# A change to a kernel

A Trainium2 kernel in Tile for eight cores. Each change is traced through the code before it is run; then its result is given, and at the end why.

## The inputs

From the reference program:

~~~python
D_MODEL = 1024
BATCH = 1
SEQ = 1024
DEPTH = 1
CONV_CH = D_MODEL
CONV_K = 31
HEAD_DIM = 128
N_HEADS = D_MODEL // HEAD_DIM
DELTA_W = N_HEADS * HEAD_DIM
SHORT_CONV = 5
N_DIR = 2
CHUNK = 64
D_FF = -(-8 * D_MODEL // (3 * 256)) * 256
PLE_DIM = 256
NORM_EPS = 1e-6
LN_EPS = 1e-5
IN_SIZES = (CONV_CH, CONV_CH, DELTA_W, DELTA_W, DELTA_W, DELTA_W,
            N_DIR * N_HEADS, N_DIR * N_HEADS, D_MODEL, D_MODEL)
IN_TOTAL = sum(IN_SIZES)
kernel_name = "hybrid_conformer_gdn_parallel_block"
_drawn_inputs = setup_float32
def setup_float32(seed: int = 0) -> dict:
    key = jax.random.key(0)
    ks = jax.random.split(key, 32)
    f32 = jnp.float32
    def nrm(k, shape, fan_in):
        return jax.random.normal(k, shape, f32) * (fan_in ** -0.5)
    def gain(k, shape):
        return 1.0 + 0.05 * jax.random.normal(k, shape, f32)
    def small(k, shape):
        return 0.01 * jax.random.normal(k, shape, f32)
    a_log = jnp.log(jax.random.uniform(ks[10], (DEPTH, N_DIR, N_HEADS), f32, 1.0, 16.0))
    dt = jnp.exp(jax.random.uniform(ks[11], (DEPTH, N_DIR, N_HEADS), f32,
                                    float(np.log(1e-3)), float(np.log(1e-1))))
    dt_bias = dt + jnp.log(-jnp.expm1(-dt))
    return {
        "x": jax.random.normal(ks[0], (BATCH, SEQ, D_MODEL), f32),
        "p": jax.random.normal(ks[1], (DEPTH, BATCH, SEQ, PLE_DIM), f32),
        "g_mix": gain(ks[2], (DEPTH, D_MODEL)),
        "w_in": nrm(ks[3], (DEPTH, D_MODEL, IN_TOTAL), D_MODEL),
        "conv_dw_w": nrm(ks[4], (DEPTH, CONV_K, CONV_CH), CONV_K),
        "conv_dw_b": small(ks[5], (DEPTH, CONV_CH)),
        "conv_ln_g": gain(ks[6], (DEPTH, CONV_CH)),
        "conv_ln_b": small(ks[7], (DEPTH, CONV_CH)),
        "w_conv_out": nrm(ks[8], (DEPTH, CONV_CH, D_MODEL), CONV_CH),
        "qkv_conv_w": nrm(ks[9], (DEPTH, SHORT_CONV, 3 * DELTA_W), SHORT_CONV),
        "a_log": a_log,
        "dt_bias": dt_bias,
        "delta_norm_g": gain(ks[12], (DEPTH, HEAD_DIM)),
        "w_delta_out": nrm(ks[13], (DEPTH, DELTA_W, D_MODEL), DELTA_W),
        "w_o": nrm(ks[14], (DEPTH, D_MODEL, D_MODEL), D_MODEL),
        "g_ffn": gain(ks[15], (DEPTH, D_MODEL)),
        "w_gate_up": nrm(ks[16], (DEPTH, D_MODEL, 2 * D_FF), D_MODEL),
        "w_down": nrm(ks[17], (DEPTH, D_FF, D_MODEL), D_FF),
        "g_pl": gain(ks[18], (DEPTH, D_MODEL)),
        "w_pl_gate": nrm(ks[19], (DEPTH, D_MODEL, D_MODEL), D_MODEL),
        "w_pl_proj": nrm(ks[20], (DEPTH, PLE_DIM, D_MODEL), PLE_DIM),
        "g_pl_proj": gain(ks[21], (DEPTH, D_MODEL)),
        "g_final": gain(ks[22], (D_MODEL,)),
    }
def setup_float32(seed=0):
    import zlib
    import numpy as np
    out = dict(_drawn_inputs(seed))
    spreads = {}
    factors = {'conv_dw_b': 8.0,
     'conv_ln_g': 2.96,
     'conv_ln_b': 28.544,
     'delta_norm_g': 4.071,
     'g_pl': 25.42,
     'g_pl_proj': 9.307,
     'g_ffn': 2.696}
    for name, (base, spread) in spreads.items():
        noise = np.random.default_rng([zlib.crc32(name.encode()), seed]).standard_normal(out[name].shape)
        drawn = base * np.exp(spread * noise) if base else spread * noise
        out[name] = __import__('jax').numpy.asarray(drawn.astype(out[name].dtype))
    for name, factor in factors.items():
        out[name] = (out[name] * factor).astype(out[name].dtype)
    return out
def setup_inputs():
    return {k: jnp.asarray(v).astype(jnp.bfloat16) for k, v in setup_float32(0).items()}
~~~

## The kernel

This version passes the check below. Parts that the changes do not touch are left out, as marked.

~~~python
import random
from contextlib import ExitStack
from concourse import mybir, bass
from concourse.libnrt import PhysicalAddress, get_dma_mask_from_physical, logical_to_physical_core_id
from concourse.masks import make_identity
BF = mybir.dt.bfloat16
F32 = mybir.dt.float32
I32 = mybir.dt.int32
A = mybir.AluOpType
ACTF = mybir.ActivationFunctionType
R = ("core_a", "core_b", "hbm")
def input_shard_spec():
    return {
        "conv_dw_w": (None, None, R),
        "conv_dw_b": (None, R),
        "a_log": (None, None, R),
        "dt_bias": (None, None, R),
        "p": (None, None, R, None),
    }
KB = 1024
LIVES = {}
def _life(names, size, a, b):
    for n in names.split():
        LIVES[n] = (size, a, b)
# ... lines 25 to 79 left out
_life("gfin", 2 * KB, 0, 12)
_life("xr2", 4 * KB, 9, 12)
_life("sqs", 4 * KB, 9, 11)
_life("identf rdg", 512, 9, 9)
_life("rB", 512, 10, 10)
_life("h2", 2 * KB, 9, 10)
_life("hb", 2 * KB, 9, 11)
_life("h3", 2 * KB, 11, 12)
_life("hh", 22 * 256, 10, 11)
_life("sg", 3 * KB, 10, 10)
# ... lines 90 to 158 left out
WEND = [8] * 4 + [9] * 2 + [10] * 11 + [11] * 6 + [12] * 2
WSTART = []
BUDGET = 192 * KB
LIMIT = 372 * KB // 2
def _starts():
    use = [sum(v[0] for v in LIVES.values() if v[1] <= p <= v[2]) for p in range(14)]
    lo = 2
    for i in range(25):
        while lo < WEND[i] and any(use[p] + 8 * KB > LIMIT for p in range(lo, WEND[i] + 1)):
            lo += 1
        WSTART.append(lo)
        for p in range(lo, WEND[i] + 1):
            use[p] += 8 * KB
        LIVES[f"w{i}"] = (8 * KB, lo, WEND[i])
_starts()
def _place():
    rnd = random.Random(1)
    for attempt in range(400):
        key = {n: (v[0] * (1 + v[2] - v[1])) * (1.0 if attempt == 0 else rnd.uniform(0.3, 1.7)) for n, v in LIVES.items()}
        done, off, top = [], {}, 0
        for n in sorted(LIVES, key=lambda n: (-key[n], n)):
# ... lines 180 to 183 left out
            for lo, hi in busy:
                if lo - o >= sz:
                    break
                o = max(o, hi)
            done.append((o, sz, a, b))
            off[n] = o
            top = max(top, o + sz)
# ... lines 191 to 193 left out
class ActSets:
    def __init__(self, tc):
        self.tc, self.nc = tc, tc.nc
        self.prev_load = None
        self.cur = []
    def _dep(self, later, earlier):
        self.tc.add_manual_dep(
            later.ins, earlier.ins.name,
            mybir.DependencyInfo(mybir.DependencyClass.NoSync, mybir.DependencyReason.DATA),
            reason="activation table order")
    def switch(self, name):
        ld = self.nc.scalar.preload_act_table_set(name)
        for i in self.cur:
            self._dep(ld, i)
        if self.prev_load is not None and not self.cur:
            self._dep(ld, self.prev_load)
        self.prev_load = ld
        self.cur = []
    def __call__(self, out, in_, func, **kw):
        i = self.nc.scalar.activation(out=out, in_=in_, func=func, **kw)
        if self.prev_load is not None:
            self._dep(i, self.prev_load)
        self.cur.append(i)
        return i
def kernel(tc, ins, outs):
# ... lines 219 to 222 left out
    LNEXP, SILU = "natural_log_exp_and_others", "silu_and_others"
# ... lines 224 to 227 left out
    with es:
        const = es.enter_context(tc.sbuf_pool(name="const", bufs=1))
        ps = es.enter_context(tc.psum_pool(name="ps", bufs=6))
        big = es.enter_context(tc.sbuf_pool(name="big", bufs=1))
        offs = _place()
        def T(name, shape, dt, bufs=1):
            if name in offs:
                return big.tile(shape, dt, name=name, tag=name, bufs=bufs, offset=offs[name])
            return const.tile(shape, dt, name=name, tag=name, bufs=bufs)
        def bank(dt=F32, tag="g", shape=None):
            return ps.tile(shape or [128, 512], dt, tag=tag, bufs={"g": 5, "f": 2, "s": 1}[tag], name=tag)
# ... lines 239 to 244 left out
        def seg(off, name):
            t = T(name, [128, 8, 128], BF)
            sp.dma_start(out=t[:], in_=wi[:, bass.ds(pid * 128 + off, 128)].rearrange("(k p) c -> p k c", p=128))
            return t
# ... lines 249 to 274 left out
        H = [slice(0, 512), slice(512, 1024)]
        W = {}
        def behind(first, later):
            tc.add_manual_dep(later.ins, first.ins.name, mybir.DependencyInfo(mybir.DependencyClass.NoSync, mybir.DependencyReason.DATA), reason="issue order")
        def gate(i, dep):
            if dep is not None:
                tc.add_manual_dep(i.ins, dep.ins.name, mybir.DependencyInfo(mybir.DependencyClass.Sync, mybir.DependencyReason.DATA), reason="load behind an exchange")
        gates = {}
        prev_w = []
        def wload(out, in_, dep):
            i = sp.dma_start(out=out, in_=in_)
            if dep is not None:
                gate(i, dep)
            if prev_w:
                behind(prev_w[-1], i)
            prev_w.append(i)
        def stage(n, dep=None):
            dep = gates.get("late") if n > 8 else dep
            first8 = [i for i in range(25) if WSTART[i] == 8][:1]
            for i in range(25):
# ... lines 295 to 297 left out
                if n == 8:
                    dep = xc2_i if i in first8 else gate_mm
                if i < 6 or i >= 23:
                    name = ["w_conv_out", "w_delta_out", "w_o"][i // 2] if i < 6 else "w_pl_gate"
                    hf = i % 2 if i < 6 else i - 23
                    v = t[:].rearrange("p (k n) -> p k n", k=8)
                    wload(v, ins[name][0][:, hf * 512:(hf + 1) * 512].rearrange("(k p) n -> p k n", p=128), dep)
                elif i < 17:
                    c = i - 6
                    v = t[:].rearrange("p (k g n) -> p k g n", k=8, g=2)
                    for g in range(2):
                        wload(v[:, :, g, :], ins["w_gate_up"][0][:, g * 2816 + c * 256: g * 2816 + (c + 1) * 256].rearrange("(k p) n -> p k n", p=128), dep)
                else:
                    c = i - 17
                    m = 4 if c < 5 else 2
                    v = t[:].rearrange("p (k n) -> p k n", k=4)
                    wload(v[:, 0:m, :], ins["w_down"][0][c * 512:c * 512 + m * 128, :].rearrange("(k p) n -> p k n", p=128), dep)
                W[i] = v
        identb = const.tile([128, 128], BF, name="identb")
        make_identity(nc, identb[:])
        identf = const.tile([128, 128], F32, name="identf")
        pool_e.tensor_copy(out=identf[:], in_=identb[:])
        ident2 = const.tile([128, 128], BF, name="ident2")
        pool_e.tensor_scalar(out=ident2[:], in0=identb[:], scalar1=2.0, scalar2=None, op0=A.mult)
        onesb = const.tile([128, 128], BF, name="onesb")
        dve.memset(onesb[:], 1.0)
        onesd = const.tile([128, 128], BF, name="onesd")
        dve.memset(onesd[:], 1.0 / 1024.0)
        onesf = const.tile([128, 128], F32, name="onesf")
        dve.memset(onesf[:], 1.0)
        cst = const.tile([128, 4], F32, name="cst")
# ... lines 329 to 332 left out
        def rpow(out, in_):
            pool_e.tensor_scalar(out=out, in0=in_, scalar1=1e-6, scalar2=None, op0=A.add)
            pool_e.tensor_tensor(out=out, in0=out, in1=cst[:, 3:4], op=A.pow)
# ... lines 336 to 344 left out
        NEG = -30000.0
# ... lines 346 to 372 left out
        with tc.high_priority(offset=4000):
# ... lines 374 to 398 left out
        def scaled(out, o, hf):
            a0, a1 = o[:], rBx[:, hf * 512:(hf + 1) * 512]
            if len(out.shape) == 3:
                a0, a1 = a0.rearrange("p (a b) -> p a b", a=4), a1.rearrange("p (a b) -> p a b", a=4)
            return dve.tensor_tensor(out=out, in0=a0, in1=a1, op=A.mult)
        def proj(w, hf, tag="g", after=None):
            o = bank(tag=tag)
            for k in range(8):
                mm = pe.matmul(o[:], w[:, k, :], hT[:, k, hf * 512:(hf + 1) * 512], start=(k == 0), stop=(k == 7))
                if k == 0 and after is not None:
                    behind(after, mm)
            proj_last[0] = mm
            return o
        pads = []
        for nm, w in (("q", wq), ("k", wk), ("v", wv)):
            pt = T("pad" + nm, [128, 1028], BF)
            pool_e.memset(pt[:, 0:2], 0.0)
            pool_e.memset(pt[:, 1026:1028], 0.0)
            pads.append(pt)
        qk_p = [proj(wq, 0), proj(wk, 0)]
        behind(proj_last[0], rb_first)
# ... lines 420 to 433 left out
        for hf in range(2):
# ... lines 435 to 438 left out
        U = T("U", [128, 4, 8], F32)
# ... lines 440 to 445 left out
        AU = T("AU", [128, 4, 8], F32)
# ... lines 447 to 455 left out
        GG = bank(F32, "s", [128, 4, 8])
        for d in range(2):
            pe.matmul(GG[:, d, :], tri[:, d, :], gg[:, d, :], start=(d == 0), stop=True, skip_group_check=True)
        pe.matmul(GG[:, 2:4, :], onesf[:], gg[:], start=False, stop=True, skip_group_check=True)
        GS = T("GS", [128, 4, 8], F32)
        dve.tensor_copy(out=GS[:], in_=GG[:])
# ... lines 462 to 479 left out
        for i, w in enumerate((wgb, wga)):
            rt = T(f"raw{i}", [128, 1024], BF)
            for hf in range(2):
                scaled(rt[:, hf * 512:(hf + 1) * 512], proj(w, hf, "f"), hf)
            raws.append(rt)
        vraw = T("vraw", [128, 8, 128], BF)
        for hf in range(2):
            scaled(pads[2][:, 2 + hf * 512:514 + hf * 512], proj(wv, hf, "f"), hf)
        for hf in range(2):
# ... lines 489 to 514 left out
        with tc.high_priority(offset=4000):
# ... lines 516 to 523 left out
            XP = T("XPt", [128, 5, 2, 8], F32)
# ... lines 525 to 535 left out
            EX = T("EX", [128, 5, 16], F32)
            st(EX[:].rearrange("p a b -> p (a b)"), XP[:].rearrange("p a b c -> p (a b c)"), ACTF.Exp)
            RC = T("RC", [128, 3, 2, 16], BF)
# ... lines 539 to 544 left out
            RCT = T("RCT", [96, 128], BF)
            rct_copy = dve.tensor_copy(out=RCT[:], in_=rtp[:])
        stage(3)
        with tc.high_priority(offset=4000):
# ... lines 549 to 552 left out
            KQ = T("KQ", [128, 16, 2, 128], BF)
            for g in range(4):
                pool_e.tensor_copy(out=Xg[g][:].rearrange("p a b c -> p (a b) c"), in_=identb[:].unsqueeze(1).broadcast_to([128, 8, 128]))
            for kind in (0, 1):
                for hf in range(2):
                    kk = bank()
                    src = kT if kind == 0 else qT
                    for c4 in range(4):
                        cs = slice((hf * 4 + c4) * 128, (hf * 4 + c4 + 1) * 128)
                        pe.matmul(kk[:, c4 * 128:(c4 + 1) * 128], kT[:, cs], src[:, cs], start=(c4 == 0), stop=True, skip_group_check=True)
                    for d in range(2):
                        eb = bank()
                        j0 = d * 8 + hf * 4
                        pe.matmul(eb[:], identb[:], mneg[:, d, kind, :].unsqueeze(1).broadcast_to([128, 4, 128]), start=True, stop=False, skip_group_check=True)
                        pe.matmul(eb[:], RCT[:], selx[:, 32 + j0:36 + j0, :].rearrange("p a b -> p (a b)"), start=False, stop=False, skip_group_check=True)
                        for c4 in range(4):
                            pe.matmul(eb[:, c4 * 128:(c4 + 1) * 128], selx[:, kind * 16 + j0 + c4, :], RCT[:], start=False, stop=True, skip_group_check=True)
                        E = T("E", [128, 512], BF, bufs=2)
                        e_exp.append(st(E[:], eb[:], ACTF.Exp))
                        if kind == 0:
                            dve.scalar_tensor_tensor(out=Ng[d * 2 + hf][:].rearrange("p a b -> p (a b)"), in0=kk[:], scalar=-1.0, in1=E[:], op0=A.mult, op1=A.mult)
                            dve.tensor_tensor(out=Ng[d * 2 + hf][:], in0=Ng[d * 2 + hf][:], in1=ident4[:], op=A.add)
                        else:
                            dve.tensor_tensor(out=KQ[:, j0:j0 + 4, 1, :], in0=kk[:].rearrange("p (a b) -> p a b", a=4), in1=E[:].rearrange("p (a b) -> p a b", a=4), op=A.mult)
        st.switch(SILU)
# ... lines 578 to 583 left out
        prm = const.tile([128, 80], F32, name="prm")
# ... lines 585 to 603 left out
        with tc.high_priority(offset=4000):
            st(vtok[:], vraw[:], ACTF.Silu)
        stage(4)
        with tc.high_priority(offset=4000):
            for l in range(7):
                b = 1 << l
                for g in range(4):
                    d = g // 2
                    N, X2 = Ng[g], Xg[g]
                    f, s_ = (0, 1) if d == 0 else (1, 0)
                    Xv = X2[:].rearrange("p x m (n two b) -> p x m n two b", two=2, b=b)
                    P = Pb[g][l % 2]
# ... lines 616 to 625 left out
                for g in range(4):
                    d = g // 2
                    X2 = Xg[g]
                    f, s_ = (0, 1) if d == 0 else (1, 0)
                    Xv = X2[:].rearrange("p x m (n two b) -> p x m n two b", two=2, b=b)
                    P = Pb[g][l % 2]
# ... lines 632 to 640 left out
                    if l < 6:
                        (dve.tensor_copy if g == 3 else act.copy)(out=x4[:, 0, :, f, :], in_=o4[:, 0])
                    (dve.tensor_copy if g == 1 else act.copy)(out=x4[:, 1, :, s_, :], in_=o4[:, 1])
        with tc.high_priority(offset=4000):
            VK = T("VK", [128, 16, 2, 128], BF)
            DQ = T("DQ", [128, 16, 128], BF)
# ... lines 647 to 655 left out
        for hf in range(2):
# ... lines 657 to 673 left out
        for hf in range(2):
# ... lines 675 to 682 left out
        for hf in range(2):
            dve.scalar_tensor_tensor(out=pl[:, H[hf]], in0=pl[:, H[hf]], scalar=pss[:, 3:4], in1=gpp[:, H[hf]], op0=A.mult, op1=A.mult)
        for hf in range(2):
# ... lines 686 to 696 left out
        with tc.high_priority(offset=2000):
# ... lines 698 to 723 left out
        with tc.high_priority(offset=2000):
# ... lines 725 to 729 left out
        def chmajor(w, src, hf, tag="g"):
            o = bank(tag=tag)
            for n4 in range(4):
                for k in range(8):
                    mm = pe.matmul(o[:, n4 * 128:(n4 + 1) * 128], W[w[hf]][:, k, n4 * 128:(n4 + 1) * 128], src[:, k, :], start=(n4 == 0 and k == 0), stop=(k == 7), skip_group_check=True)
                    first_mm.setdefault(w[hf], mm)
                    last_mm[w[hf]] = mm
            return o[:].rearrange("p (a b) -> p a b", a=4)
        stage(6)
        with tc.high_priority(offset=4000):
            UW = VK
            AQ = T("AQ", [128, 16, 2, 128], BF)
            order = []
            for i in range(4):
                order += [(0, 2 * i), (1, 6 - 2 * i)]
            def make_aq(n, d, c):
                j = d * 8 + c
                o2 = bank()
                o2v = o2[:].rearrange("p (e a b) -> p e a b", e=2, a=2)
                for e in range(2):
                    pe.matmul(o2v[:, e, 1], qtok[:, c + e, :], DQ[:, j + e, :], start=(e == 0), stop=False, skip_group_check=True)
                for e in range(2):
                    pe.matmul(o2v[:, e], UW[:, j + e, 1, :], KQ[:, j + e], start=False, stop=True, skip_group_check=True)
                (dve.tensor_copy if n % 2 else act.copy)(out=AQ[:, j:j + 2], in_=o2v)
            for n, (d, c) in enumerate(order):
                j = d * 8 + c
                g, m = d * 2 + c // 4, c % 4
                o = bank()
                for e in range(2):
                    pe.matmul(o[:, e * 256:(e + 1) * 256], Xg[g][:, 1, m + e, :], VK[:, j + e].rearrange("p a b -> p (a b)"), start=(e == 0), stop=True, skip_group_check=True)
                ov = o[:].rearrange("p (e a b) -> p e a b", e=2, a=2)
                (act.copy if n % 2 else dve.tensor_copy)(out=UW[:, j:j + 2], in_=ov)
                if n >= 2:
                    make_aq(n - 2, *order[n - 2])
            for n in (6, 7):
                make_aq(n, *order[n])
        stage(7)
        with tc.high_priority(offset=4000):
            S = [T(f"S{d}", [128, 8, 128], BF) for d in range(2)]
            for step in range(7):
                for d in range(2):
                    c = step if d == 0 else 7 - step
                    nx = c + 1 if d == 0 else c - 1
                    j = d * 8 + c
                    o = bank(F32, "g", [128, 128])
                    pe.matmul(o[:], KQ[:, j, 0, :], UW[:, j, 0, :], start=True, stop=(step == 0))
                    if step:
                        pe.matmul(o[:], AQ[:, j, 0, :], S[d][:, c, :], start=False, stop=True)
                    if step:
                        dve.scalar_tensor_tensor(out=S[d][:, nx, :], in0=S[d][:, c, :], scalar=EX[:, 3, j:j + 1], in1=o[:], op0=A.mult, op1=A.add)
                    else:
                        act.copy(out=S[d][:, nx, :], in_=o[:])
        with tc.high_priority(offset=4000):
            ob_ = []
            for hf in range(2):
                o = bank()
                for c4 in range(4):
                    c = hf * 4 + c4
                    first = c4 == 0
                    oc = o[:, c4 * 128:(c4 + 1) * 128]
                    for d in range(2):
                        j = d * 8 + c
                        pe.matmul(oc, UW[:, j, 0, :], KQ[:, j, 1, :], start=first, stop=False, skip_group_check=True)
                        first = False
                        if not (c == 0 and d == 0) and not (c == 7 and d == 1):
                            pe.matmul(oc, S[d][:, c, :], AQ[:, j, 1, :], start=False, stop=True, skip_group_check=True)
                ob_.append(o)
            sso = bank(F32, "g", [128, 8])
            osqs = []
            for hf in range(2):
                osq = T("osq", [128, 512], BF, bufs=2)
                act.activation(out=osq[:], in_=ob_[hf][:], func=ACTF.Square)
                for c4 in range(4):
                    pe.matmul(sso[:, hf * 4 + c4:hf * 4 + c4 + 1], osq[:, c4 * 128:(c4 + 1) * 128], onesb[:, 0:1], start=(hf == 0 and c4 == 0), stop=True, skip_group_check=True)
            oz = T("oz", [128, 2, 512], F32)
            dve.tensor_tensor(out=oz[:, 0], in0=ob_[0][:], in1=zs[:, H[0]], op=A.mult)
            orr = T("orr", [128, 2, 8], F32)
            dve.tensor_scalar(out=orr[:, 0, :], in0=sso[:], scalar1=1.0 / 128.0, scalar2=1e-6, op0=A.mult, op1=A.add)
            pool_e.tensor_tensor(out=orr[:, 1, :], in0=orr[:, 0, :], in1=cst[:, 3:4].broadcast_to([128, 8]), op=A.pow)
            oz_i = dve.tensor_tensor(out=oz[:, 1], in0=ob_[1][:], in1=zs[:, H[1]], op=A.mult)
            rbs = []
            for hf in range(2):
                dg = T("dg", [128, 4, 128], BF, bufs=2)
                dg_i = dve.tensor_tensor(out=dg[:], in0=ident4[:], in1=orr[:, 1, hf * 4:hf * 4 + 4].unsqueeze(2).broadcast_to([128, 4, 128]), op=A.mult)
                rbo = bank()
                pe.matmul(rbo[:], onesb[:], dg[:].rearrange("p a b -> p (a b)"), start=True, stop=True)
                rbs.append(rbo)
                behind(xc_i, dg_i)
            for hf in range(2):
                send_i = dve.tensor_tensor(out=send2[:, hf * 4:hf * 4 + 4, :], in0=oz[:, hf].rearrange("p (a b) -> p a b", a=4), in1=rbs[hf][:].rearrange("p (a b) -> p a b", a=4), op=A.mult)
            behind(oz_i, xc_i)
            behind(send_i, xc2_i)
        yT = T("yT", [128, 8, 128], BF)
        xown = T("xown", [128, 1024], BF)
        got2 = T("got2", [128, 8, 128], BF)
        with tc.collective(replica_groups=G8, shared_outs=[got2[:]], sems=1) as cc:
            (r,) = cc.sems
            n = cc.remote_dma_broadcast_einops(got2[:], send2[:], remote_sem=r, rearrange="R P S F -> S P R F")
            cc.wait_inc(r, n, acquire=[got2[:]])
        gotg = T("gotg", [128, 8, 2, 128], BF)
        with tc.collective(replica_groups=G8, shared_outs=[gotg[:]], sems=1) as cc:
            (r,) = cc.sems
            n = cc.remote_dma_broadcast_einops(gotg[:].rearrange("p r a b -> p r (a b)"), sendg[:].rearrange("p r a b -> p r (a b)"), remote_sem=r, rearrange="R P S F -> S P R F")
            cc.wait_inc(r, n, acquire=[gotg[:]])
        t2s = []
        with tc.high_priority(offset=4000):
            for hf in range(2):
                o = chmajor((2, 3), got2, hf)
                t2 = T("t2", [128, 4, 128], F32, bufs=2)
                t2_i = dve.scalar_tensor_tensor(out=t2[:], in0=gotg[:, hf * 4:hf * 4 + 4, 1, :], scalar=1.0, in1=o, op0=A.add, op1=A.mult)
                t2s.append(t2)
                if hf == 0:
                    gate_mm = gates["late"] = tanh_i
                    wload(xown[:], x[bass.ds(pid * 128, 128), :], xc2_i)
                    stage(8, gate_mm)
        for hf in range(2):
            o = chmajor((0, 1), cn, hf, "f")
            t1 = T("t1", [128, 4, 128], F32, bufs=2)
            t1_i = dve.scalar_tensor_tensor(out=t1[:], in0=gotg[:, hf * 4:hf * 4 + 4, 0, :], scalar=1.0, in1=o, op0=A.add, op1=A.mult)
            if hf:
                behind(y_i, t1_i)
            y_i = dve.tensor_tensor(out=yT[:, hf * 4:hf * 4 + 4, :], in0=t1[:], in1=t2s[hf][:], op=A.add)
        behind(rp_i, first_mm[2])
        behind(last_mm[3], first_mm[0])
        stage(9)
        xr2 = T("xr2", [128, 1024], F32)
        nst = T("nst", [128, 3, 4], F32)
        first_tr = {}
        def half_T(hf, gcol, dst, i, src, sc, after=None, before=None):
            hb = T("hb", [128, 512], BF, bufs=2)
            act.activation(out=hb[:], in_=src, func=ACTF.Copy, scale=sc)
            sq = T("sqs", [128, 512], F32, bufs=2)
            act.activation(out=sq[:], in_=src, func=ACTF.Square, scale=sc / 32.0, accum_out=nst[:, i, hf:hf + 1])
            if hf == 0:
                pool_e.tensor_scalar(out=nst[:, i, 2:3], in0=nst[:, i, 0:1], scalar1=1e-6, scalar2=None, op0=A.add)
            tp = bank(BF, "g", [128, 4, 128])
            for k in range(4):
                tr = pe.transpose(tp[:, k, :], hb[:, k * 128:(k + 1) * 128], identb[:])
                if k == 0:
                    ftr = tr
                    if after is not None:
                        behind(after, tr)
            if before is not None:
                behind(tr, before)
            first_tr[i, hf] = ftr
            return dve.tensor_tensor(out=dst[:, hf * 4:hf * 4 + 4, :], in0=tp[:], in1=prm[:, gcol + hf * 4:gcol + hf * 4 + 4].unsqueeze(2).broadcast_to([128, 4, 128]), op=A.mult)
        def rstd(i):
            pool_e.tensor_scalar(out=nst[:, i, 2:3], in0=nst[:, i, 2:3], scalar1=nst[:, i, 1:2], scalar2=None, op0=A.add)
            pool_e.tensor_tensor(out=nst[:, i, 3:4], in0=nst[:, i, 2:3], in1=cst[:, 3:4], op=A.pow)
            return nst[:, i, 3:4]
        h2 = T("h2", [128, 8, 128], BF)
        xo = []
        mms = []
        for hf in range(2):
            o = bank()
            pe.matmul(o[:], ident2[:], xown[:, H[hf]], start=True, stop=False)
            for k in range(8):
                mms.append(pe.matmul(o[:], yT[:, k, :], W[4 + hf][:, k, :], start=False, stop=(k == 7)))
            xo.append(o)
        for hf in range(2):
            half_T(hf, 64, h2, 0, xo[hf][:], 0.5, mms[12] if hf == 0 else None, mms[14] if hf == 0 else None)
        for hf in range(2):
            dve.tensor_scalar(out=xr2[:, H[hf]], in0=xo[hf][:], scalar1=0.5, scalar2=None, op0=A.mult)
        r0 = rstd(0)
        rdg = T("rdg", [128, 128], F32)
        dve.tensor_scalar(out=rdg[:], in0=identf[:], scalar1=r0, scalar2=None, op0=A.mult)
        rB = T("rB", [128, 128], F32)
        rb = bank(F32, "s", [128, 128])
        rbm = pe.matmul(rb[:], onesf[:], rdg[:], start=True, stop=True)
        act.copy(out=rB[:], in_=rb[:])
        stage(10)
        hh = T("hh", [128, 22, 128], BF)
        for c in range(11):
            o = bank()
            ov = o[:].rearrange("p (g a b) -> p g a b", g=2, a=2)
            first = True
            for g in range(2):
                for a in range(2):
                    for k in range(8):
                        fm = pe.matmul(ov[:, g, a], W[6 + c][:, k, g, a * 128:(a + 1) * 128], h2[:, k, :], start=first, stop=(k == 7), skip_group_check=True)
                        first = False
            if c == 0:
                behind(fm, rbm)
            gu = T("gu", [128, 2, 2, 128], F32, bufs=3)
            dve.tensor_tensor(out=gu[:].rearrange("p g a b -> p (g a) b"), in0=o[:].rearrange("p (x b) -> p x b", b=128), in1=rB[:].unsqueeze(1).broadcast_to([128, 4, 128]), op=A.mult)
            sg = T("sg", [128, 2, 128], F32, bufs=3)
            st(sg[:], gu[:, 0], ACTF.Silu)
            dve.tensor_tensor(out=hh[:, 2 * c:2 * c + 2, :], in0=gu[:, 1], in1=sg[:], op=A.mult)
        stage(11)
        gfin = T("gfin", [128, 1024], BF)
        h3 = T("h3", [128, 8, 128], BF)
        do, dmm = [], []
        for hf in range(2):
            o = bank()
            for f in range(22):
                mm = pe.matmul(o[:], hh[:, f, :], W[17 + f // 4][:, f % 4, H[hf]], start=(f == 0), stop=(f == 21))
                dmm.append(mm)
            do.append(o)
        for hf in range(2):
            o = do[hf]
            dve.tensor_tensor(out=xr2[:, H[hf]], in0=o[:], in1=xr2[:, H[hf]], op=A.add)
            if hf == 1:
                po = [bank() for _ in range(2)]
                for h_ in range(2):
                    for k in range(4):
                        pm = pe.matmul(po[h_][:], h3[:, k, :], W[23 + h_][:, k, :], start=(k == 0), stop=False)
                        if h_ == 0:
                            pk = pm
            half_T(hf, 72, h3, 1, xr2[:, H[hf]], 1.0, dmm[30] if hf == 0 else pk, dmm[40] if hf == 0 else None)
            dve.tensor_tensor(out=xr2[:, H[hf]], in0=xr2[:, H[hf]], in1=pl[:, H[hf]], op=A.add)
        r1 = rstd(1)
        rh = T("rh", [128, 1], F32)
        pool_e.tensor_scalar(out=rh[:], in0=r1, scalar1=0.5, scalar2=None, op0=A.mult)
        stage(12)
        wload(gfin[:], ins["g_final"][:].partition_broadcast(128), gate_mm)
        ob = T("ob", [128, 1024], BF)
        for hf in range(2):
            for k in range(4, 8):
                pe.matmul(po[hf][:], h3[:, k, :], W[23 + hf][:, k, :], start=False, stop=(k == 7))
        tg = T("tg", [128, 1024], F32)
        fst = T("fst", [128, 4], F32)
        cq = [slice(n * 256, (n + 1) * 256) for n in range(4)]
        t_i, s_i = [], []
        for n, cs in enumerate(cq):
            t_i.append(st(tg[:, cs], po[n // 2][:, (n % 2) * 256:(n % 2) * 256 + 256], ACTF.Tanh, scale=rh[:]))
            e = pool_e if n == 1 else dve
            e.tensor_tensor(out=tg[:, cs], in0=tg[:, cs], in1=pl[:, cs], op=A.mult)
            l_i = e.tensor_tensor(out=tg[:, cs], in0=tg[:, cs], in1=xr2[:, cs], op=A.add)
            sq = T("sqf", [128, 256], F32, bufs=2)
            s_i.append(act.activation(out=sq[:], in_=tg[:, cs], func=ACTF.Square, scale=1.0 / 32.0, accum_out=nst[:, 2, 1:2] if n == 3 else fst[:, n:n + 1]))
            if n == 0:
                pool_e.tensor_scalar(out=nst[:, 2, 0:1], in0=fst[:, 0:1], scalar1=1e-6, scalar2=None, op0=A.add)
            if n == 2:
                pool_e.tensor_scalar(out=nst[:, 2, 2:3], in0=nst[:, 2, 0:1], scalar1=fst[:, 1:2], scalar2=fst[:, 2:3], op0=A.add, op1=A.add)
        behind(t_i[1], s_i[0])
        behind(t_i[3], s_i[2])
        for n, cs in enumerate(cq):
            behind(l_i, dve.tensor_tensor(out=tg[:, cs], in0=tg[:, cs], in1=gfin[:, cs], op=A.mult))
        r2 = rstd(2)
        dve.tensor_scalar(out=ob[:, cq[0]], in0=tg[:, cq[0]], scalar1=r2, scalar2=None, op0=A.mult)
        act.activation(out=ob[:, cq[1]], in_=tg[:, cq[1]], func=ACTF.Copy, scale=r2)
        dve.tensor_scalar(out=ob[:, cq[2]], in0=tg[:, cq[2]], scalar1=r2, scalar2=None, op0=A.mult)
        dve.tensor_scalar(out=ob[:, cq[3]], in0=tg[:, cq[3]], scalar1=r2, scalar2=None, op0=A.mult)
        every = T("every", [128, 8, 1024], BF)
        NP = 4
        with tc.collective(replica_groups=G8, shared_outs=[every[:]], sems=NP) as cc:
            for arm in tc.SwitchCoreId([mybir.EngineType.Pool], n=512):
                base = arm.logical - arm.logical % 8
                me = arm.logical % 8
                phys = [logical_to_physical_core_id(base + d, node_id_4=arm.node_id_4, trn_type="TRN2") for d in range(8)]
                pa = PhysicalAddress.from_phys(phys[0], node_id=arm.node_id_4)
                m = get_dma_mask_from_physical(phys[me], phys[0])
                for q in range(NP):
                    cs = slice(q * (1024 // NP), (q + 1) * (1024 // NP))
                    cc.remote_dma_fused([bass.RemoteDMATransfer(dma_engine_mask=m, src=ob[:, cs], dst=bass.Dst(every[:, me, cs], rid=pa.rid, pnc=pa.pnc, write_sem=cc.sems[q].sem))])
                if me == 0:
                    tot = sum(bin(get_dma_mask_from_physical(p_, phys[0])).count("1") for p_ in phys)
                    for q in range(NP):
                        cs = slice(q * (1024 // NP), (q + 1) * (1024 // NP))
                        cc.wait_inc(cc.sems[q], tot, acquire=[every[:, :, cs]])
        with tc.If(pid == 0):
            for q in range(NP):
                cs = slice(q * (1024 // NP), (q + 1) * (1024 // NP))
                sp.dma_start(out=outs[0][0][:, cs].rearrange("(r p) f -> p r f", p=128), in_=every[:, :, cs])
~~~

## The check

Each version is built for the chip and then run in the instruction-level simulator with its race detector on. The run must end, and the outputs must be finite and agree with the reference within bounds. A version can fail by a data race, a semaphore race, a deadlock, NaN or inf, wrong values, a read of memory that it has not written, or a refusal by the build. The simulator fills memory that was never written with NaN and refuses most reads of bytes that still belong to an earlier tile. Tile gives a tile its slot at its first write; tiles of one tag take their slots in the order in which the code first writes them, while other ready work may be reordered; a deadlock over slots is found when the kernel is built. The race detector takes semaphore waits and drains, with what follows from them, as order. Queue order serves between TensorE's matmuls and transposes, except in the row-tile case below; on another engine it does not order a compute instruction's write after an earlier compute instruction's read, whatever the distance. It also counts as data races, when nothing orders them, two engines on one PSUM bank and 32-partition quadrant, reads included; two matmuls from different row tiles of one tiling mode into one bank and quadrant; and two Pool instructions in which different Q7 cores both read or both write the same 16 partitions, the cores being counted from each operand's start partition. A wait on an engine's compute instruction covers its earlier compute instructions. Most reads of SBUF or PSUM bytes last written under another tensor's name are refused, padding included.

## Change 1, to the kernel above

~~~diff
--- before.py
+++ after.py
@@ -929,13 +929,14 @@
             o = do[hf]
             dve.tensor_tensor(out=xr2[:, H[hf]], in0=o[:], in1=xr2[:, H[hf]], op=A.add)
             if hf == 1:
-                po = [bank() for _ in range(2)]
-                for h_ in range(2):
-                    for k in range(4):
-                        pm = pe.matmul(po[h_][:], h3[:, k, :], W[23 + h_][:, k, :], start=(k == 0), stop=False)
-                        if h_ == 0:
-                            pk = pm
-            half_T(hf, 72, h3, 1, xr2[:, H[hf]], 1.0, dmm[30] if hf == 0 else pk, dmm[40] if hf == 0 else None)
+                po = [bank()]
+                for k in range(4):
+                    pm = pe.matmul(po[0][:], h3[:, k, :], W[23][:, k, :], start=(k == 0), stop=False)
+            half_T(hf, 72, h3, 1, xr2[:, H[hf]], 1.0, dmm[30] if hf == 0 else pm, dmm[40] if hf == 0 else None)
+            if hf == 1:
+                po.append(bank())
+                for k in range(4):
+                    pe.matmul(po[1][:], h3[:, k, :], W[24][:, k, :], start=(k == 0), stop=False)
             dve.tensor_tensor(out=xr2[:, H[hf]], in0=xr2[:, H[hf]], in1=pl[:, H[hf]], op=A.add)
         r1 = rstd(1)
         rh = T("rh", [128, 1], F32)
~~~

### Trace

1. The diff has two places, both inside `for hf in range(2)` after the down projection.
   - Hunk a: at hf == 1 `po` becomes a one-element list. Only `po[0]` gets its four k = 0..3 matmuls with `W[23]` there. The name `pk` goes.
   - Hunk b: the `after` argument of `half_T` for hf == 1 is `pm` instead of `pk`.
   - Hunk c: after `half_T` at hf == 1, `po.append(bank())` and four matmuls with `W[24]` into `po[1]`.
   - Touched: PSUM tag "g" (5 buffers), h3, W[23], W[24]. No semaphore, SBUF tag or shape changes.

2. Names first. In trip hf = 0 the expression is `dmm[30] if hf == 0 else pm`. The conditional does not evaluate `pm`, which is unbound at that moment. In trip hf = 1 `pm` is bound by the loop just above and is the k = 3 matmul into `po[0]`. The old `pk` was also the k = 3 matmul of h_ = 0, so the edge `behind(after, tr)` starts from the same instruction as before. `pk` is read nowhere else in the printed tail. Later lines use `po[hf]` for hf 0, 1 and `po[n // 2]` for n 0..3, so indices 0 and 1. The list has length 2 by then.

3. PSUM slots by hand. `bank` gives "g" 5 buffers, "f" 2 and "s" 1, which is 8 banks in all. Order of first writes in "g" from the down projection on:
   - before: do0, do1, tp0, po0, po1, tp1.
   - after: do0, do1, tp0, po0, tp1, po1.

   The first five take all five slots, so tp1 is now the fifth and po1 the sixth. The sixth needs a release. do0 has as accessors dmm[0..21] and `dve.tensor_tensor(out=xr2[:, H[0]], in0=o[:], ...)`. None of them depends on po1 or tp1, so do0 can be released. Even with do1 still held, po1 gets a slot.

4. Can do0 itself get a slot? The eleven gate/up banks are each read by the DVE multiply into `gu`. The xo banks are read by `half_T(hf, 64, ...)` and the `xr2` scaling. All those readers precede the down projection by data, so those slots come back.

5. Is there a cycle through the issue edges? Edges for hf = 0: the first tp0 transpose behind dmm[30], dmm[40] behind the last tp0 transpose. dmm[30] and dmm[40] are f = 8 and f = 18 of the second half (22 per half). tp0 needs hb of half 0, which needs `xr2[:, H[0]]`, which needs dmm[0..21]. This is forward only.
   Edges for hf = 1: the first tp1 transpose behind pm. pm needs h3[:, 0:4] from the DVE multiply of tp0, plus W[23]. It does not need tp1. tp1 also needs hb of half 1, from `xr2[:, H[1]]`, from do1, from dmm[43]. Nothing there waits on po1.

6. The new constraint is the tag order: po1's first write now follows tp1's first write. po1's matmuls need h3[:, 0:4], W[24] and the slot. Could tp1 wait for po1? Its inputs are hb and `identb`, and its only manual edge is pm. In the old order tp1 did follow po1's first write; that link is reversed, and no printed edge keeps the old direction. The graph remains acyclic.

7. h3 accesses. In trip hf = 1 `half_T` writes `dst[:, 4:8, :]` and returns. The four new-position matmuls read `h3[:, k, :]` for k = 0, 1, 2, 3, written by the hf = 0 call. The slices are disjoint. The write of 4..7 is now earlier in the program than po1's reads, but it shares no element with them. If the tracker coarsened to the whole tile, it would only add a wait on an instruction that itself does not depend on po1. The later reads of k = 4..7 come after the write in code, as before.

8. Accumulation bits. po0: k = 0 has `start=True`, k = 1..3 and 4..6 accumulate, k = 7 stops. Between k = 3 and k = 4, tp1's transposes and po1's start run. The Trainium skill's PSUM page says a `first_mm` matmul clears bits over its own 2 KiB bank and the quadrants written, and that a 2-byte transpose clears its bank's bits too. tp1 is BF [128, 4, 128], 1 KiB, padded to its own bank; po0, po1 and tp1 are live tiles in different banks. po0's bits therefore survive. For po1, k = 0 clears its bank and the rest accumulate; no other start hits that bank before k = 7.

9. What if po1 inherits do0's bank with bits set? Its k = 0 matmul has `start=True` and covers all 512 columns and 128 partitions, so the stale sums are overwritten. The previous reader, the DVE add for hf = 0, is a cross-engine reader; the slot release depends on all accessors, so a wait stands between. The same release closes a bank collision between that DVE read and the PE write.

10. Other engines near the moved matmuls. DVE reads tp1 (`in0=tp[:]`) while PE may write po1: separate banks. `Tanh` reads `po[0]` and `po[1]`, with data dependencies on the k = 7 matmuls written in code before it. All matmuls near the moved ones use 128 contraction rows, so no distinct row tiles arise there, and queue order serves on PE.

11. Weights. `W[24]` is set by `stage`, whose loop head is partly left out. The old code read `W[24]` in the same hf == 1 block, before the same `stage(12)`, and the new read is placed slightly later. WEND for 24 is 12, and the k = 4..7 reads after `stage(12)` already hold the tile, so its life is not lengthened. Operand shapes: `W[24][:, k, :]` is [128, 512] BF, h3 [128, 128] BF, output [128, 512] F32, one bank. These are legal.

12. Numbers: each po half still sums the same eight products in the order k = 0..7. hb, nst, rstd and the pl addition are untouched; only the PE placement of four matmuls moved.

13. Weighing. The riskiest new access is po1's first write taking the sixth "g" slot behind tp1. It is closed by the DVE add that drains do0 and by the fact that tp1 depends only on hb and pm. No race, slot cycle, stale read or value change follows from the printed lines. The forecast is that the version passes.

Verdict before the run: it passes the check (chance of passing: 96 in 100).

### Result

The version passed the check.

## Why change 1 passed

A near version deadlocked:

~~~text
concourse.bass_interp.DeadlockException: Deadlock detected!
Tile every_2680 (needed by I-2681, InstRemoteDMABroadcastHostgenTriggerAnt from kernel.py::977) is waiting for a slot of tag 'every' (without tag= or offset=, a tile's tag is its name) of pool 'big' (bufs=1); live tiles on the bytes of that tag's free slots: w23_2072.
If tiles on the same bytes must be live at the same time, give one of them other bytes, for example with offset= or a larger ring window.
Core 0, ins I-2617, InstMatmult from kernel.py::935 deadlocked waiting for instruction I-2629, InstMatmult from kernel.py::867 to start in instruction I-2617
[cut]
~~~

From that version to this one:

~~~diff
--- before.py
+++ after.py
@@ -930,13 +930,12 @@
             dve.tensor_tensor(out=xr2[:, H[hf]], in0=o[:], in1=xr2[:, H[hf]], op=A.add)
             if hf == 1:
-                po = [bank() for _ in range(2)]
-                for h_ in range(2):
-                    for k in range(4):
-                        pm = pe.matmul(po[h_][:], h3[:, k, :], W[23 + h_][:, k, :], start=(k == 0), stop=False)
-                        if h_ == 0:
-                            pk = pm
-                        elif k == 0:
-                            pn = pm
-            half_T(hf, 72, h3, 1, xr2[:, H[hf]], 1.0, dmm[30] if hf == 0 else pk, dmm[40] if hf == 0 else pn)
+                po = [bank()]
+                for k in range(4):
+                    pm = pe.matmul(po[0][:], h3[:, k, :], W[23][:, k, :], start=(k == 0), stop=False)
+            half_T(hf, 72, h3, 1, xr2[:, H[hf]], 1.0, dmm[30] if hf == 0 else pm, dmm[40] if hf == 0 else None)
+            if hf == 1:
+                po.append(bank())
+                for k in range(4):
+                    pe.matmul(po[1][:], h3[:, k, :], W[24][:, k, :], start=(k == 0), stop=False)
             dve.tensor_tensor(out=xr2[:, H[hf]], in0=xr2[:, H[hf]], in1=pl[:, H[hf]], op=A.add)
         r1 = rstd(1)
~~~

The risky part is the order of PE work around tp1 and `po[1]`. Tile gives slots of tag "g" in the order in which the code first writes the tiles (the check's rule).

In the near version both po banks were written before `half_T`, so the first transpose into tp1 had to follow the k == 0 matmul into `po[1]`. That matmul was `pn`, passed as `before`, and `behind(tr, before)` made it wait for the last tp1 transpose. This is a cycle.

The message names the pair: I-2617, a matmul from 935, which by the hunk header is the `pm = pe.matmul(po[h_]...` line, waits for I-2629, an InstMatmult from 867, which, counted back over the printed lines, is the `pe.transpose` of `half_T`. The `every` tile waiting on `w23_2072` is likely a consequence: `W[23]` still has reads for k = 4..7 behind the stuck work.

Here `po.append(bank())` and its four matmuls stand after `half_T`, and `before` is None at hf == 1. Slot order now runs tp1, then `po[1]`. The remaining edge `behind(after, tr)` starts from `pm`, the k = 3 matmul into `po[0]`, which needs only `h3[:, 0:4]`, `W[23]` and an earlier slot. The sixth bank, `po[1]`, can take the slot freed once `do[0]` is read by the DVE add. Each po tile keeps its own bank, so the interleaved `start=True` clears nothing of the other.

On a chip. No chip run of this version is shown, and a pass in the simulator leaves that open.

The trace in hindsight. The forecast was right. One reason in step 4 is false: the `xr2` scaling reads the xo banks, but no down projection matmul takes data from it; it precedes only the DVE add that reads `xr2`. The conclusion stands, since the scaling needs nothing but xo and its slot, and the gate/up banks that reuse the xo slots already wait for it. Step 1 also announces two places and then lists three. Step 6 decided it: it asked whether tp1 could wait for po1 and found only hb, `identb` and the edge from pm, with the tag order reversed. Steps 3 and 5 supply the slot count and the absence of a cycle; recounted, dmm[30] and dmm[40] are f = 8 and f = 18 of the second half, and `po[1]` is the sixth "g" tile from do0. The pass settles the slot doubt of steps 3 and 4, which is decided when the kernel is built, and, for the simulator only, the stale-bits doubts of steps 8 and 9. Step 11 touches `stage`, partly left out, but rests on the old read of `W[24]`. The near version's `before` edge was not before the trace.

To carry over. When matmuls into a tile move across another tile of the same tag, list the first writes in code order and check that no manual issue edge puts the first write of the earlier tile behind an instruction of the later one.
